# A change to a kernel

A Trainium2 kernel in Tile. Each change is traced through the code before it is run; then its result is given, and at the end why.

## The inputs

From the reference program:

~~~python
D_MODEL = 1024
BATCH = 1
SEQ = 1024
DEPTH = 2
BRANCH_W = D_MODEL // 2
N_BRANCHES = 3
POOL_WINDOWS = (2, 4, 8, 16)
POOL_GROUPS = 4
POOL_GROUP_W = BRANCH_W // POOL_GROUPS
RET_HEADS = 4
RET_HEAD_DIM = BRANCH_W // RET_HEADS
RET_CHUNK = 128
ROPE_BASE = 10000.0
RWKV_HEAD_DIM = 64
RWKV_HEADS = BRANCH_W // RWKV_HEAD_DIM
RWKV_W_LORA = 64
RWKV_A_LORA = 64
RWKV_SHIFT_W = 3 * BRANCH_W + RWKV_W_LORA + RWKV_A_LORA
IN_SPLIT_SIZES = (BRANCH_W, BRANCH_W, BRANCH_W, BRANCH_W, BRANCH_W, BRANCH_W,
                  RWKV_SHIFT_W, BRANCH_W, N_BRANCHES * D_MODEL)
D_IN = sum(IN_SPLIT_SIZES)
NORM_EPS = 1e-6
RET_NORM_EPS = 1e-5
RWKV_NORM_EPS = 64e-5
kernel_name = "hybrid_pool_retention_rwkv7_gated_parallel"
_drawn_inputs = setup_inputs
def setup_inputs(seed: int = 0) -> dict:
    key = jax.random.key(seed)
    ks = jax.random.split(key, 24)
    L, D, W = DEPTH, D_MODEL, BRANCH_W
    nrm = jax.random.normal
    f32 = jnp.float32
    return {
        "x": nrm(ks[0], (BATCH, SEQ, D), f32),
        "c": nrm(ks[1], (BATCH, D), f32),
        "positions": jnp.broadcast_to(jnp.arange(SEQ, dtype=jnp.int32), (BATCH, SEQ)),
        "norm_g": 1.0 + 0.05 * nrm(ks[2], (L, D), f32),
        "w_ada": 0.5 * D ** -0.5 * nrm(ks[3], (L, D, 3 * D), f32),
        "b_ada": 0.01 * nrm(ks[4], (L, 3 * D), f32),
        "w_in": D ** -0.5 * nrm(ks[5], (L, D, D_IN), f32),
        "pool_w": POOL_GROUP_W ** -0.5 * nrm(ks[6], (L, POOL_GROUPS, POOL_GROUP_W, POOL_GROUP_W), f32),
        "pool_scale": 1.0 + 0.1 * nrm(ks[7], (L, W), f32),
        "ret_norm_g": 1.0 + 0.05 * nrm(ks[8], (L, W), f32),
        "rwkv_shift_mu": jax.random.uniform(ks[9], (L, RWKV_SHIFT_W), f32),
        "rwkv_w0": jax.random.uniform(ks[10], (L, W), f32, -6.0, 1.0),
        "rwkv_w2": 0.5 * RWKV_W_LORA ** -0.5 * nrm(ks[11], (L, RWKV_W_LORA, W), f32),
        "rwkv_a0": 0.1 * nrm(ks[12], (L, W), f32),
        "rwkv_a2": 0.5 * RWKV_A_LORA ** -0.5 * nrm(ks[13], (L, RWKV_A_LORA, W), f32),
        "rwkv_k_k": 0.85 + 0.05 * nrm(ks[14], (L, W), f32),
        "rwkv_k_a": 1.0 + 0.05 * nrm(ks[15], (L, W), f32),
        "rwkv_r_k": 0.1 * nrm(ks[16], (L, RWKV_HEADS, RWKV_HEAD_DIM), f32),
        "rwkv_ln_w": 1.0 + 0.05 * nrm(ks[17], (L, W), f32),
        "rwkv_ln_b": 0.01 * nrm(ks[18], (L, W), f32),
        "w_branch": W ** -0.5 * nrm(ks[19], (L, N_BRANCHES, W, D), f32),
        "w_out": D ** -0.5 * nrm(ks[20], (L, D, D), f32),
        "final_g": 1.0 + 0.05 * nrm(ks[21], (D,), f32),
    }
def setup_inputs(seed=0):
    import zlib
    import numpy as np
    out = dict(_drawn_inputs(seed))
    spreads = {}
    factors = {'b_ada': 4.673,
     'pool_scale': 3.8,
     'ret_norm_g': 7.291,
     'rwkv_w2': 7.6,
     'rwkv_a0': 8.0,
     'rwkv_k_k': 4.199,
     'rwkv_k_a': 4.306,
     'rwkv_ln_w': 6.786,
     'rwkv_ln_b': 46.861}
    for name, (base, spread) in spreads.items():
        noise = np.random.default_rng([zlib.crc32(name.encode()), seed]).standard_normal(out[name].shape)
        drawn = base * np.exp(spread * noise) if base else spread * noise
        out[name] = __import__('jax').numpy.asarray(drawn.astype(out[name].dtype))
    for name, factor in factors.items():
        out[name] = (out[name] * factor).astype(out[name].dtype)
    return out
~~~

## The kernel

This version passes the check below. Parts that the changes do not touch are left out, as marked.

~~~python
import math
from collections import deque
from contextlib import ExitStack
import concourse.bass as bass
import concourse.tile as tile
from concourse import mybir
from concourse._compat import with_exitstack
F32 = mybir.dt.float32
F32R = mybir.dt.float32r
I32 = mybir.dt.int32
AF = mybir.ActivationFunctionType
ALU = mybir.AluOpType
PSUM = bass.MemoryType.PSUM
DRAM = bass.MemoryType.DRAM
P = 128
D = 1024
T = 1024
L = 2
W = 512
HF = 512
NKT = D // P
# ... lines 22 to 27 stand in the diff
RWKV_EPS = 64e-5
VEC = {}
_n = 0
for _k, _c in (
    ("norm_g", 8), ("b_ada", 24), ("pool_scale", 4), ("ret_g", 4), ("mu_k", 4),
    ("mu_r", 4), ("mu_v", 4), ("mu_l", 1), ("w0", 4), ("a0", 4), ("k_k", 4),
    ("k_a", 4), ("r_k", 4), ("ln_w", 4), ("ln_b", 4), ("final_g", 8),
# ... lines 35 to 38 left out
CST = {}
# ... lines 40 to 67 left out
def trunk_kernel(ctx, tc, xT, cvec, pos, vecs, consts, w_ada, w_all, pool_w, lora_w, out):
    nc = tc.nc
    cp = ctx.enter_context(tc.tile_pool(name="cp", bufs=1))
    hp_ = ctx.enter_context(tc.tile_pool(name="hb", bufs=32))
    wp = ctx.enter_context(tc.tile_pool(name="wp", bufs=2))
    gp = ctx.enter_context(tc.tile_pool(name="gp", bufs=1))
    rp = ctx.enter_context(tc.tile_pool(name="rp", bufs=4))
    tp = ctx.enter_context(tc.tile_pool(name="tp", bufs=4))
    sp = ctx.enter_context(tc.tile_pool(name="sp", bufs=2))
    ps_a = ctx.enter_context(tc.tile_pool(name="psa", bufs=3, space=PSUM))
    ps_m = ctx.enter_context(tc.tile_pool(name="psm", bufs=2, space=PSUM))
    ps_c = ctx.enter_context(tc.tile_pool(name="psc", bufs=2, space=PSUM))
    dp = ctx.enter_context(tc.tile_pool(name="dp", bufs=1, space=DRAM))
    uid = [0]
    def nm(s):
        uid[0] += 1
        return f"{s}_{uid[0]}"
    def slot(tag, n, w=HF):
        def f(s, dt=F32):
            return tp.tile([P, w], dt, tag=tag, name=nm(s), bufs=n)
# ... lines 88 to 97 stand in the diff
        return ps_m.tile([P, HF], F32, tag="mx", name=nm(s))
    def hb(s):
        return hp_.tile([P, HF], F32R, tag="hb", name=nm(s))
    def r8(s):
        return rp.tile([P, 2048], F32, tag="r8", name=nm(s))
    cst = cp.tile([P, NCST], F32, name="cst")
    nc.sync.dma_start(out=cst, in_=consts)
    def cs(k, n=None):
        o = CST[k]
        return cst[:, o : o + n] if n else cst[:, o : o + 1]
    ident = cs("ident", 128)
# ... lines 109 to 117 left out
    mod = [cp.tile([P, 24], F32, name=f"mod{l}") for l in range(L)]
    acoef = [cp.tile([P, 8], F32, name=f"acoef{l}") for l in range(L)]
# ... lines 120 to 126 left out
    def vv(l, k, i):
        o = VEC[k] + i
        return vec[l][:, o : o + 1]
# ... lines 130 to 132 left out
    def ada(l, j):
        acc = [t_lt("ada_acc") for _ in range(2)]
        for kt in range(NKT):
            for h in range(2):
                w = mo("wada")
                nc.sync.dma_start(out=w, in_=w_ada[l, j, kt, h])
                if kt == 0:
                    nc.vector.tensor_scalar_mul(acc[h], w, cact[:, 0:1])
                else:
# ... lines 142 to 151 stand in the diff
                start=True,
                stop=True,
            )
        o = VEC["b_ada"] + 8 * j
        nc.vector.tensor_tensor(
            mod[l][:, 8 * j : 8 * j + 8], ps[:, 0:8], vec[l][:, o : o + 8], op=ALU.add
        )
        if j == 1:
            g = VEC["norm_g"]
            nc.vector.scalar_tensor_tensor(
# ... lines 162 to 174 stand in the diff
    rope_d = dp.tile([2, 2, P, HF], F32, name="rope_d")
# ... lines 176 to 184 stand in the diff
            pi = t_mo("posi", I32)[:, 0:HF]
            nc.sync.dma_start(out=pi, in_=pos[:, s].to_broadcast([P, HF]))
            ang = mo("ang")
# ... lines 188 to 198 stand in the diff
            nc.vector.tensor_tensor(n, n, m, op=ALU.add)
            for a in (n, ang):
                nc.vector.tensor_scalar(a, a, PI_F, -PI_F, op0=ALU.min, op1=ALU.max)
            nc.scalar.activation(n, n, AF.Sin)
            nc.scalar.activation(ang, ang, AF.Sin)
# ... lines 204 to 229 stand in the diff
    def wprep(big=False):
        if wnext[0] >= len(wlist):
# ... lines 232 to 234 left out
        if big:
            t = r8("wbig")
        parts = []
        for j in range(2):
            if big:
                o = j * D
                hi, lo = t[:, o : o + HF].bitcast(F32R), t[:, o + HF : o + D].bitcast(F32R)
            else:
                hi = wp.tile([P, HF], F32R, tag="wh", name=nm("wh"), bufs=3)
                lo = wp.tile([P, HF], F32R, tag="wl", name=nm("wl"), bufs=3)
            raw = wp.tile([P, HF], F32, tag="wr", name=nm("wr"), bufs=3)
            nc.sync.dma_start(out=raw, in_=w_all[l, i, j])
            split(raw, hi, lo)
            parts.append((hi, lo))
        wready.append((ORDER[i], parts))
    def wget(item):
        it, parts = wready.popleft()
        assert it == item, (it, item)
        return parts
    def mm3(ps, w, rhs, start, stop):
        whi, wlo = w
# ... lines 256 to 315 stand in the diff
        for h in range(2):
            ux = u[h]
            cur, step = ux, 1
            while step < w:
                nxt = t_mo("pt")
                lo = 2 * step - 1
                nc.gpsimd.tensor_tensor(
                    nxt[:, lo:XW], cur[:, lo:XW], cur[:, lo - step : XW - step], op=ALU.add
                )
                cur = nxt
                step *= 2
            d = mo("pd")
            nc.vector.scalar_tensor_tensor(
                d, cur[:, 16:XW], 1.0 / w, ux[:, 16:XW], op0=ALU.mult, op1=ALU.subtract
            )
            if h == 0:
# ... lines 332 to 346 stand in the diff
        nc.vector.tensor_reduce(mean, y3, axis=mybir.AxisListType.X, op=ALU.add)
        nc.vector.tensor_scalar_mul(mean, mean, 1.0 / w)
        yc = tile_("yc")
        yc3 = yc.rearrange("p (n w) -> p n w", w=w)
        nc.vector.tensor_tensor(
            yc3, y3, mean.unsqueeze(2).to_broadcast([P, n, w]), op=ALU.subtract
        )
        sq = tile_("ysq")
        nc.scalar.square(sq, yc)
        var = sp.tile([P, n], F32, tag="vr", name=nm("vr"))
# ... lines 357 to 359 left out
        nc.scalar.activation(var, var, AF.Sqrt, bias=eps, scale=1.0 / w)
        nc.vector.reciprocal(var, var)
        nc.vector.tensor_tensor(yc3, yc3, var.unsqueeze(2).to_broadcast([P, n, w]), op=ALU.mult)
        return yc
    def ret_task(l, hd, qT, kT, vT, sg):
        gC = math.exp(math.log1p(-(2.0 ** (-5.0 - hd))) * 128)
        dm = cs("causal", P).unsqueeze(1).to_broadcast([P, 4, P])
        hc = lambda k: cst[:, CST[k] + hd : CST[k] + hd + 1]
        tl, rg, eps_rh = hc("tail"), hc("rowg"), hc("reps")
        v3 = lambda t: t.rearrange("p (c n) -> p c n", n=P)
        prev = None
        for h in range(2):
# ... lines 372 to 422 stand in the diff
        BK = r8("BK").rearrange("p (c j t) -> p c j t", j=2, t=CH)
        G = gp.tile([P, 32, P], F32, tag="G", name=nm("G"))
        BKt = r8("BKt").rearrange("p (c n) -> p c n", n=P)
        Z = r8("Z").rearrange("p (c n) -> p c n", n=P)
        pc = sp.tile([P, 16], F32, tag="pc", name=nm("pc"))
# ... lines 428 to 543 stand in the diff
            q = slice(32 * b, 32 * b + 32)
            nc.vector.transpose(
# ... lines 546 to 552 stand in the diff
            n = 31 - i
            pr = tm[:, 0 : n * i].rearrange("p (t s) -> p t s", s=i)
            nc.vector.tensor_tensor(
                pr,
                M3[:, i + 1 :, i : i + 1].to_broadcast([64, n, i]),
                M3[:, i : i + 1, 0:i].to_broadcast([64, n, i]),
# ... lines 559 to 621 stand in the diff
                y = t_ri("y")
# ... lines 623 to 679 stand in the diff
            nc.gpsimd.memset(am[:, 0:1], 0.0)
        else:
            nc.vector.tensor_copy(am[:, 0:1], am_prev[:, HF : HF + 1])
        nc.vector.scalar_tensor_tensor(
            dst, ps, omu[l][:, mui : mui + 1], am[:, 0:HF], op0=ALU.mult, op1=ALU.add
# ... lines 685 to 691 stand in the diff
        nc.vector.tensor_tensor(dst, ps, cos, op=ALU.mult)
# ... lines 693 to 711 stand in the diff
        nc.sync.dma_start(out=lw, in_=lora_w[l])
        pw = cp.tile([P, W], F32, tag="pw", name=f"pw{l}")
        nc.sync.dma_start(out=pw, in_=pool_w[l])
        hs = h_cur
        st = {}
        ams = {}
        def evac(item, ps, h):
            kind = item[0]
            if kind == "lora":
                d = t_lt("lt")
                st.setdefault("lt", [None, None])[h] = d
                ams["lora"] = shift_evac(l, 12, ps, h, ams.get("lora"), d)
                nc.scalar.activation(d[0:64, :], d[0:64, :], AF.Tanh)
            elif kind in ("k", "r", "v"):
                i = item[1]
# ... lines 727 to 745 stand in the diff
                nc.scalar.activation(s, ps, AF.Silu)
                nc.vector.scalar_tensor_tensor(o, o, vv(l, "ln_b", i), s, op0=ALU.add, op1=ALU.mult)
                nc.sync.dma_start(out=od[l][2, i, h], in_=o)
            elif kind == "pu":
                u = t_mi("pu")
                pv = st.setdefault(item, [None, None])
                if h == 0:
                    nc.gpsimd.memset(u[:, 0:16], 0.0)
                else:
                    nc.gpsimd.tensor_copy(u[:, 0:16], pv[0][:, HF : HF + 16])
                pv[h] = u
                nc.scalar.copy(u[:, 16 : HF + 16], ps)
            elif kind in ("pg", "rg"):
                s = mi("silu")
                nc.scalar.activation(s, ps, AF.Silu)
                st.setdefault(item, [None, None])[h] = s
# ... lines 762 to 772 stand in the diff
                rotary(ps, h, d)
            elif kind == "rv":
                d = mi("rv")
                st.setdefault(item, [None, None])[h] = d
                nc.scalar.copy(d, ps)
# ... lines 778 to 782 left out
        def in_tile2(ws):
            pss = [acc_ps(), acc_ps()]
            for j in range(2):
                for h in range(2):
                    mm3(pss[h], ws[j], hs[h][4 * j : 4 * j + 4], j == 0, j == 1)
# ... lines 788 to 793 stand in the diff
                evac(it, in_tile(ws, h), h)
        idx = 3
        while ORDER[idx][0] != "gate":
            it = ORDER[idx]
            ws = wget(it)
            wprep()
# ... lines 800 to 808 stand in the diff
        def split_o(G, row, kt, o, h):
            hi = G[:, kt * T + h * HF : kt * T + (h + 1) * HF].bitcast(F32R)
            lo = mi("olo").bitcast(F32R)
            split(o, hi, lo)
            row.append((hi, lo))
        def new_o():
            return gp.tile([P, 32, P], F32, tag="G", name=nm("oG")).rearrange("p a b -> p (a b)")
        def load_o(n):
            res = []
            G = new_o()
            for kt in range(4):
# ... lines 820 to 827 left out
        while ORDER[idx][0] != "out":
# ... lines 829 to 842 left out
            else:
# ... lines 844 to 847 left out
                for d in (d0, d0 + 1):
                    for h in range(2):
# ... lines 850 to 854 left out
                        if n == 0:
                            nc.vector.tensor_tensor(m, ps, s, op=ALU.mult)
                        else:
                            nc.vector.tensor_tensor(s, ps, s, op=ALU.mult)
                            nc.gpsimd.tensor_tensor(m, m, s, op=ALU.add)
                        merged[d][h] = m
                if n == 2 and d0 >= 4:
                    for d in range(0, 6) if d0 == 4 else (6, 7):
                        for h in range(2):
                            a, b = hb("mhi"), hb("mlo")
                            split(merged[d][h], a, b)
# ... lines 866 to 874 stand in the diff
                ws = wget(it)
                left = len(ORDER) - 1 - idx
                for _ in range(1 if left else 3):
                    wprep(big=not left)
                xr = (t_ri if h else mi)("xres")
                src = xT if l == 0 else xd[0]
                nc.sync.dma_start(out=xr, in_=src[d, h])
                ps = acc_ps()
                for j in range(2):
                    mm3(ps, ws[j], [merged[k][h] for k in range(4 * j, 4 * j + 4)], j == 0, j == 1)
                nc.vector.scalar_tensor_tensor(
                    xr, ps, mod[l][:, 16 + d : 17 + d], xr, op0=ALU.mult, op1=ALU.add
# ... lines 887 to 903 stand in the diff
    f = lambda k: np.ascontiguousarray(np.asarray(inputs[k]))
    arr = {}
    x = f("x").reshape(T, D)
    arr["xT"] = np.ascontiguousarray(x.T.reshape(8, P, 2, HF).transpose(0, 2, 1, 3))
    arr["cvec"] = np.ascontiguousarray(f("c").reshape(8, P).T)
    arr["pos"] = f("positions").reshape(1, T)
    col = lambda a, n: a.reshape(L, n, P).transpose(0, 2, 1)
    mu = f("rwkv_shift_mu")
    fg = np.broadcast_to(f("final_g")[None], (L, D))
# ... lines 913 to 989 left out
~~~

## The check

Each version is built for the chip and then run in the instruction-level simulator with its race detector on. The run must end, and the outputs must be finite and agree with the reference within bounds. A version can fail by a data race, a semaphore race, a deadlock, NaN or inf, wrong values, a read of memory that it has not written, or a refusal by the build. The simulator fills memory that was never written with NaN and refuses most reads of bytes that still belong to an earlier tile. Tile gives a tile its slot at its first write; tiles of one tag take their slots in the order in which the code first writes them, while other ready work may be reordered; a deadlock over slots is found when the kernel is built. The race detector takes semaphore waits and drains, with what follows from them, as order. Queue order serves between TensorE's matmuls and transposes, except in the row-tile case below; on another engine it does not order a compute instruction's write after an earlier compute instruction's read, whatever the distance. It also counts as data races, when nothing orders them, two engines on one PSUM bank and 32-partition quadrant, reads included; two matmuls from different row tiles of one tiling mode into one bank and quadrant; and two Pool instructions in which different Q7 cores both read or both write the same 16 partitions, the cores being counted from each operand's start partition. A wait on an engine's compute instruction covers its earlier compute instructions. Most reads of SBUF or PSUM bytes last written under another tensor's name are refused, padding included.

## Change 1, to the kernel above

~~~diff
--- before.py
+++ after.py
@@ -22,6 +22,7 @@
 WINDOWS = (2, 4, 8, 16)
 RH = 4
 CH = 64
+LAT = 1.0
 KAPPA = math.exp(-0.5)
 NORM_EPS = 1e-6
 RET_EPS = 1e-5
@@ -88,10 +89,12 @@
         return f
     t_rk = slot("rk", 4)
     t_lt = slot("lt", 2)
-    t_ri = slot("ri", 8)
+    t_ri = slot("ri", 7)
     t_mi = slot("mi", 8, HF + 16)
-    t_mo = slot("mo", 6, HF + 64)
-    t_vp = slot("vp", 2, HF + CH)
+    t_mo = slot("mo", 4, HF + 64)
+    t_vp = slot("vp", 2)
+    t_am = slot("am", 2, HF + 4)
+    t_cs = slot("cs", 2)
     mi = lambda s: t_mi(s)[:, 0:HF]
     mo = lambda s: t_mo(s)[:, 0:HF]
     def mx(s):
@@ -142,10 +145,10 @@
                     nc.vector.scalar_tensor_tensor(
                         acc[h], w, cact[:, kt : kt + 1], acc[h], op0=ALU.mult, op1=ALU.add
                     )
-            yield
+            yield 4000
         ps = mx("adaps")
         for m in range(8):
-            nc.tensor.matmul(
+            mmul(
                 ps[:, m : m + 1],
                 lhsT=acc[m // 4][:, (m % 4) * P : (m % 4 + 1) * P],
                 rhs=cs("ones"),
@@ -162,13 +165,6 @@
                 acoef[l], mod[l][:, 8:16], 1.0, vec[l][:, g : g + 8], op0=ALU.add, op1=ALU.mult
             )
         yield
-    def drain(*names):
-        while any(lanes[n] for n in names):
-            for n in names:
-                advance(n)
-    def finish(task):
-        while task in lanes["rwkv"]:
-            advance("rwkv")
     def run(gen):
         for _ in gen:
             pass
@@ -176,9 +172,12 @@
     def rope_tables():
         MAGIC = 12582912.0
         TWO_PI = 2.0 * math.pi
-        c1 = 6.28125
-        c2 = float.fromhex("0x1.fb5p-10")
-        c3 = TWO_PI - c1 - c2
+        cw, left = [], TWO_PI
+        for _ in range(3):
+            e = 2.0 ** (math.frexp(left)[1] - 8)
+            cw.append(math.floor(left / e) * e)
+            left -= cw[-1]
+        cw.append(left)
         PI_F = 3.1415925
         for h in range(2):
             s = slice(h * HF, (h + 1) * HF)
@@ -188,11 +187,12 @@
             nc.vector.tensor_copy(ang, pi)
             nc.vector.tensor_scalar_mul(ang, ang, cs("freq"))
             n = mo("nrot")
-            nc.vector.tensor_scalar(n, ang, 1.0 / TWO_PI, MAGIC, op0=ALU.mult, op1=ALU.add)
-            nc.vector.tensor_scalar_sub(n, n, MAGIC)
-            for cc in (c1, c2, c3):
-                nc.vector.scalar_tensor_tensor(ang, n, -cc, ang, op0=ALU.mult, op1=ALU.add)
-            yield
+            for big in (4096.0, 1.0):
+                nc.vector.tensor_scalar(n, ang, 1.0 / (TWO_PI * big), MAGIC, op0=ALU.mult, op1=ALU.add)
+                nc.vector.tensor_scalar_sub(n, n, MAGIC)
+                for cc in cw:
+                    nc.vector.scalar_tensor_tensor(ang, n, -cc * big, ang, op0=ALU.mult, op1=ALU.add)
+                yield 6000
             m = mo("over")
             nc.vector.tensor_scalar_add(n, ang, math.pi / 2)
             nc.vector.tensor_scalar(m, n, math.pi, -TWO_PI, op0=ALU.is_gt, op1=ALU.mult)
@@ -204,26 +204,51 @@
             nc.vector.tensor_scalar_mul(ang[64:128, :], ang[64:128, :], -1.0)
             nc.sync.dma_start(out=rope_d[0, h], in_=n)
             nc.sync.dma_start(out=rope_d[1, h], in_=ang)
-            yield
+            yield 6000
     xd = [dp.tile([8, 2, P, HF], F32, name=f"xd{l}") for l in range(1)]
     od = [dp.tile([3, 4, 2, P, HF], F32, name=f"od{l}") for l in range(L)]
-    lanes = {"rwkv": deque(), "mix": deque(), "ada": deque()}
-    rate = {"rwkv": 1.4, "mix": 0.7, "ada": 0.3}
-    credit = {k: 0.0 for k in lanes}
+    names = ("norm", "post", "rwkv", "mix", "ada")
+    lanes = {k: deque() for k in names}
+    due = {k: 0.0 for k in names}
+    clock = [0.0]
     def advance(k):
         q = lanes[k]
         if not q:
             return False
         try:
-            next(q[0])
+            dt = next(q[0])
         except StopIteration:
             q.popleft()
+            dt = 0.0
+        due[k] = max(due[k], clock[0]) + LAT * (dt or 0.0)
         return True
     def pump():
-        for k in lanes:
-            credit[k] = min(credit[k] + rate[k], 3.0) if lanes[k] else 0.0
-            while credit[k] >= 1.0 and advance(k):
-                credit[k] -= 1.0
+        for k in names:
+            while lanes[k] and due[k] <= clock[0] and advance(k):
+                pass
+    def drain(*ks):
+        while any(lanes[k] for k in ks):
+            for k in ks:
+                if lanes[k]:
+                    clock[0] = max(clock[0], due[k])
+                    advance(k)
+    def finish(k, task):
+        while task in lanes[k]:
+            clock[0] = max(clock[0], due[k])
+            advance(k)
+    def add(k, task):
+        if not lanes[k]:
+            due[k] = clock[0]
+        lanes[k].append(task)
+        return task
+    def mmul(out, lhsT, rhs, start=True, stop=True, **kw):
+        n = rhs.free_size()
+        fast = rhs.dtype == F32R
+        clock[0] += max(n, lhsT.free_size() if n > 1 else 16) / 2.4 * (1 if fast else 4)
+        nc.tensor.matmul(out, lhsT=lhsT, rhs=rhs, start=start, stop=stop, **kw)
+    def trans(out, in_):
+        clock[0] += 107.0
+        nc.tensor.transpose(out, in_, ident)
     wlist = [(l, i) for l in range(L) for i in range(len(ORDER))]
     wready = deque()
     wnext = [0]
@@ -256,60 +281,68 @@
         for k in range(4):
             rh, rl = rhs[k]
             for j, (a, b) in enumerate(((whi, rh), (whi, rl), (wlo, rh))):
-                nc.tensor.matmul(
+                mmul(
                     ps,
-                    lhsT=a[:, k * P : (k + 1) * P],
-                    rhs=b,
+                    a[:, k * P : (k + 1) * P],
+                    b,
                     start=(start and k == 0 and j == 0),
                     stop=(stop and k == 3 and j == 2),
                 )
-            if k % 2 == 1:
                 pump()
     def acc_ps():
         return ps_a.tile([P, HF], F32, tag="acc", name=nm("acc"))
     def split(src, hi, lo):
         nc.scalar.copy(hi, src)
         nc.gpsimd.tensor_tensor(lo, src, hi.bitcast(F32), op=ALU.subtract)
-    def token_rstd(xs, h):
-        acc = t_lt("ssum")
-        for kt in range(NKT):
-            if kt == 0:
-                nc.scalar.square(acc, xs[kt])
-            else:
-                sq = mo("sq")
-                nc.scalar.square(sq, xs[kt])
-                nc.vector.tensor_tensor(acc, acc, sq, op=ALU.add)
+    def sq_acc(acc, x, first):
+        if first:
+            nc.scalar.square(acc, x)
+        else:
+            sq = mo("sq")
+            nc.scalar.square(sq, x)
+            nc.vector.tensor_tensor(acc, acc, sq, op=ALU.add)
+    def rstd_task(acc, res):
         ps = mx("ssps")
         for j in range(4):
-            nc.tensor.matmul(
-                ps[:, j : j + 1], lhsT=acc[:, j * P : (j + 1) * P], rhs=cs("ones"), start=True, stop=True
-            )
+            mmul(ps[:, j : j + 1], acc[:, j * P : (j + 1) * P], cs("ones"))
         rn = sp.tile([P, 4], F32, tag="rn", name=nm("rn"))
         nc.scalar.activation(rn, ps[:, 0:4], AF.Sqrt, bias=eps_n, scale=1.0 / D)
         nc.vector.reciprocal(rn, rn)
+        yield 2500
         bc = mx("rbc")
         for j in range(4):
-            nc.tensor.matmul(
-                bc[:, j * P : (j + 1) * P],
-                lhsT=rn[:, j : j + 1].to_broadcast([P, P]),
-                rhs=ident,
-                start=True,
-                stop=True,
-            )
-        return bc
-    def make_h(l, xs, h):
-        bc = token_rstd(xs, h)
-        res = []
+            mmul(bc[:, j * P : (j + 1) * P], rn[:, j : j + 1].to_broadcast([P, P]), ident)
+        res.append(bc)
+    def norm_task(l, xs, acc, res, wait):
+        yield wait
+        box = []
+        yield from rstd_task(acc, box)
         for kt in range(NKT):
-            nc.vector.tensor_tensor(xs[kt], xs[kt], bc, op=ALU.mult)
-            nc.scalar.activation(
-                xs[kt], xs[kt], AF.Identity, bias=mod[l][:, kt : kt + 1], scale=acoef[l][:, kt : kt + 1]
-            )
-            hi, lo = hb("hhi"), hb("hlo")
-            nc.vector.tensor_copy(hi, xs[kt])
-            nc.gpsimd.tensor_tensor(lo, xs[kt], hi.bitcast(F32), op=ALU.subtract)
-            res.append((hi, lo))
-        return res
+            nc.vector.tensor_tensor(xs[kt], xs[kt], box[0], op=ALU.mult)
+            affine(l, kt, xs[kt], res)
+        yield 0
+    def final_task(xs, acc, h):
+        yield 2500
+        box = []
+        yield from rstd_task(acc, box)
+        for d in range(8):
+            nc.vector.scalar_tensor_tensor(
+                xs[d], xs[d], vv(0, "final_g", d), box[0], op0=ALU.mult, op1=ALU.mult
+            )
+            nc.sync.dma_start(out=out[d, h], in_=xs[d])
+        yield 0
+    def affine(l, kt, x, res):
+        nc.scalar.activation(
+            x, x, AF.Identity, bias=mod[l][:, kt : kt + 1], scale=acoef[l][:, kt : kt + 1]
+        )
+        hi, lo = hb("hhi"), hb("hlo")
+        if kt % 2:
+            nc.scalar.copy(hi, x)
+            nc.vector.tensor_tensor(lo, x, hi.bitcast(F32), op=ALU.subtract)
+        else:
+            nc.vector.tensor_copy(hi, x)
+            nc.gpsimd.tensor_tensor(lo, x, hi.bitcast(F32), op=ALU.subtract)
+        res.append((hi, lo))
     def pool_task(l, g, u, sg, pw):
         w = WINDOWS[g]
         XW = HF + 16
@@ -332,15 +365,15 @@
                 o = CST["cnt"] + 16 * g
                 nc.vector.tensor_tensor(d[:, 0:w], cur[:, 16 : 16 + w], cst[:, o : o + w], op=ALU.mult)
                 nc.vector.tensor_tensor(d[:, 0:w], d[:, 0:w], ux[:, 16 : 16 + w], op=ALU.subtract)
-            yield
+            yield 1500 + 1400 * int(math.log2(w))
             ps = mx("pps")
-            nc.tensor.matmul(ps, lhsT=pw[:, g * P : (g + 1) * P], rhs=d, start=True, stop=True)
+            mmul(ps, lhsT=pw[:, g * P : (g + 1) * P], rhs=d, start=True, stop=True)
             o = mo("po")
             nc.vector.scalar_tensor_tensor(
                 o, ps, vv(l, "pool_scale", g), sg[h], op0=ALU.mult, op1=ALU.mult
             )
             nc.sync.dma_start(out=od[l][0, g, h], in_=o)
-            yield
+            yield 1500
     def layer_norm(y, n, w, eps, tile_):
         y3 = y.rearrange("p (n w) -> p n w", w=w)
         mean = sp.tile([P, n], F32, tag="mn", name=nm("mn"))
@@ -372,51 +405,51 @@
             cl = lambda t, c: t[:, c * P : (c + 1) * P]
             ps = mx("rs")
             for c in range(4):
-                nc.tensor.matmul(cl(ps, c), lhsT=cl(kT[h], c), rhs=cl(qT[h], c), start=True, stop=True)
+                mmul(cl(ps, c), lhsT=cl(kT[h], c), rhs=cl(qT[h], c), start=True, stop=True)
             sm = mo("rsm")
             nc.vector.scalar_tensor_tensor(v3(sm), v3(ps), rg, dm, op0=ALU.mult, op1=ALU.mult)
-            yield
+            yield 1300
             ps = mx("rkt")
             for c in range(4):
-                nc.tensor.transpose(cl(ps, c), cl(kT[h], c), ident)
+                trans(cl(ps, c), cl(kT[h], c))
             kt = mo("rkt")
             nc.scalar.activation(kt, ps, AF.Copy, scale=tl)
             ps = mx("rvt")
             for c in range(4):
-                nc.tensor.transpose(cl(ps, c), cl(vT[h], c), ident)
+                trans(cl(ps, c), cl(vT[h], c))
             vt = mo("rvt")
             nc.scalar.copy(vt, ps)
-            yield
+            yield 1500
             kv = mx("rkv")
             for c in range(4):
-                nc.tensor.matmul(cl(kv, c), lhsT=cl(kt, c), rhs=cl(vt, c), start=True, stop=True)
+                mmul(cl(kv, c), lhsT=cl(kt, c), rhs=cl(vt, c), start=True, stop=True)
             R = []
             for c in range(4):
                 R.append(prev)
-                nx = sp.tile([P, P], F32, tag="R", name=nm("R"), bufs=5)
+                nx = sp.tile([P, P], F32, tag="R", name=nm("R"), bufs=4)
                 if prev is None:
                     nc.vector.tensor_copy(nx, cl(kv, c))
                 else:
                     nc.vector.scalar_tensor_tensor(nx, prev, gC, cl(kv, c), op0=ALU.mult, op1=ALU.add)
                 prev = nx
-            yield
+            yield 1800
             ops = mx("ro")
             for c in range(4):
-                nc.tensor.matmul(
+                mmul(
                     cl(ops, c), lhsT=cl(sm, c), rhs=cl(vt, c), start=True, stop=R[c] is None
                 )
                 if R[c] is not None:
-                    nc.tensor.matmul(cl(ops, c), lhsT=cl(qT[h], c), rhs=R[c], start=False, stop=True)
-            yield
+                    mmul(cl(ops, c), lhsT=cl(qT[h], c), rhs=R[c], start=False, stop=True)
+            yield 1500
             yn = layer_norm(ops, 4, P, eps_rh, mo)
-            yield
+            yield 4200
             ps = mx("rot")
             for c in range(4):
-                nc.tensor.transpose(cl(ps, c), cl(yn, c), ident)
+                trans(cl(ps, c), cl(yn, c))
             ob = mo("rob")
             nc.vector.scalar_tensor_tensor(ob, ps, vv(l, "ret_g", hd), sg[h], op0=ALU.mult, op1=ALU.mult)
             nc.sync.dma_start(out=od[l][1, hd, h], in_=ob)
-            yield
+            yield 1500
     def rwkv_task(l, hp, kT, rT, vp, lt, lw):
         hc = slice(hp * P, (hp + 1) * P)
         AR = r8("AR").rearrange("p (c j t) -> p c j t", j=2, t=CH)
@@ -428,116 +461,98 @@
         c3 = lambda t: t.rearrange("p (c t) -> p c t", t=CH)
         one64 = cs("ones").to_broadcast([P, CH])
         rm = cs("rmask", P).unsqueeze(1).to_broadcast([P, 4, P])
+        jt = lambda t, rows, c: t[rows, c, :, :].rearrange("p j t -> p (j t)")
         bvs = []
         for h in range(2):
             cr = slice(8 * h, 8 * h + 8)
             ps = mx("lw")
-            nc.tensor.matmul(ps, lhsT=lw[0:64, hc], rhs=lt[h][0:64, :], start=True, stop=True)
+            mmul(ps, lw[0:64, hc], lt[h][0:64, :])
             sg = t_ri("sg")
             nc.scalar.activation(sg, ps, AF.Sigmoid, bias=vv(l, "w0", hp))
+            yield 400
             ps = mx("la")
-            nc.tensor.matmul(ps, lhsT=lw[64:128, hc], rhs=lt[h][64:128, :], start=True, stop=True)
+            mmul(ps, lw[64:128, hc], lt[h][64:128, :])
             aT = t_ri("aT")
             nc.scalar.activation(aT, ps, AF.Sigmoid, bias=vv(l, "a0", hp))
             sq = t_ri("ksq")
             nc.scalar.activation(sq, kT[h], AF.Square, scale=vv(l, "k_k", hp))
-            yield
             Lc = t_ri("Lc")
             for c in range(8):
                 cc = slice(c * CH, (c + 1) * CH)
                 nc.vector.tensor_tensor_scan(Lc[:, cc], one64, sg[:, cc], 0.0, op0=ALU.mult, op1=ALU.add)
+            yield 2800
             nps = mx("nps")
             for j in range(4):
-                nc.tensor.matmul(
-                    nps[:, 2 * j : 2 * j + 2],
-                    lhsT=sq[:, j * P : (j + 1) * P],
-                    rhs=cs("bone2", 2),
-                    start=True,
-                    stop=True,
-                )
+                mmul(nps[:, 2 * j : 2 * j + 2], sq[:, j * P : (j + 1) * P], cs("bone2", 2))
             rn = sp.tile([P, 8], F32, tag="krn", name=nm("krn"))
             nc.scalar.activation(rn, nps[:, 0:8], AF.Sqrt)
             nc.vector.tensor_scalar_max(rn, rn, 1e-12)
             nc.vector.reciprocal(rn, rn)
-            yield
+            rx = sq
+            nc.vector.tensor_copy(
+                rx.rearrange("p (a b) -> p a b", b=64), rn.unsqueeze(2).to_broadcast([P, 8, 64])
+            )
             Ep = sg
             nc.scalar.activation(Ep, Lc, AF.Exp, scale=-KAPPA)
             nc.scalar.activation(Lc, Lc, AF.Exp, scale=KAPPA)
             Em = Lc
-            rx = sq
-            nc.vector.tensor_copy(
-                rx.rearrange("p (a b) -> p a b", b=64), rn.unsqueeze(2).to_broadcast([P, 8, 64])
-            )
+            yield 3500
             bc = mx("kbc")
             for j in range(4):
-                nc.tensor.matmul(
-                    bc[:, j * P : (j + 1) * P],
-                    lhsT=rx[:, j * P : (j + 1) * P],
-                    rhs=ident,
-                    start=True,
-                    stop=True,
-                )
+                trans(bc[:, j * P : (j + 1) * P], rx[:, j * P : (j + 1) * P])
             kkn = t_ri("kkn")
             nc.vector.scalar_tensor_tensor(kkn, kT[h], vv(l, "k_k", hp), bc, op0=ALU.mult, op1=ALU.mult)
-            yield
             k3, E3 = c3(kkn), c3(Ep)
+            nc.gpsimd.tensor_tensor(BK[:, cr, 0, :], k3, c3(aT), op=ALU.mult)
             nc.vector.scalar_tensor_tensor(
                 AR[:, cr, 0, 1:CH], k3[:, :, 1:CH], -1.0, E3[:, :, 0 : CH - 1], op0=ALU.mult, op1=ALU.mult
             )
             nc.vector.tensor_scalar_mul(AR[:, cr, 0, 0:1], k3[:, :, 0:1], -1.0)
             nc.vector.tensor_tensor(AR[:, cr, 1, :], c3(rT[h]), E3, op=ALU.mult)
             nc.vector.tensor_copy(pc[:, 8 * h : 8 * h + 8], E3[:, :, CH - 1])
-            yield
-            nc.gpsimd.tensor_tensor(kkn, kkn, aT, op=ALU.mult)
-            nc.vector.tensor_tensor(BK[:, cr, 0, :], k3, c3(Em), op=ALU.mult)
+            nc.vector.tensor_tensor(BK[:, cr, 0, :], BK[:, cr, 0, :], c3(Em), op=ALU.mult)
             nc.vector.tensor_scalar(
                 aT, aT, vv(l, "k_a", hp), oka[l][:, hp : hp + 1], op0=ALU.mult, op1=ALU.add
             )
             nc.vector.tensor_tensor(aT, aT, kT[h], op=ALU.mult)
             nc.vector.tensor_tensor(BK[:, cr, 1, :], c3(aT), c3(Em), op=ALU.mult)
-            yield
             rk = sq
             nc.vector.scalar_tensor_tensor(rk, rT[h], vv(l, "r_k", hp), aT, op0=ALU.mult, op1=ALU.mult)
+            yield 2500
+            ps = mx("vt")
+            for c in range(4):
+                trans(ps[:, c * P : (c + 1) * P], vp[h][:, c * P : (c + 1) * P])
+            for par in range(2):
+                nc.scalar.copy(
+                    Z[64:128, 8 * h + par : 8 * h + 8 : 2, :],
+                    ps[64 * par : 64 * par + 64, :].rearrange("p (c n) -> p c n", n=P),
+                )
+            yield 1500
             ps = mx("bon")
-            nc.tensor.matmul(ps, lhsT=cs("bone", P), rhs=rk, start=True, stop=True)
+            mmul(ps, cs("bone", P), rk)
             bv = t_ri("bv")
-            nc.vector.tensor_tensor(bv, ps, vp[h][:, CH:], op=ALU.mult)
+            nc.vector.tensor_tensor(bv, ps, vp[h], op=ALU.mult)
             bvs.append(bv)
-            yield
+            yield 1300
             for q in range(2):
-                ps = mx("vt")
+                ps = mx("bt")
+                c0 = 8 * h + 4 * q
                 for c in range(4):
-                    o = (4 * q + c) * CH
-                    nc.tensor.transpose(ps[:, c * P : (c + 1) * P], vp[h][:, o : o + P], ident)
-                c0 = 8 * h + 4 * q
-                nc.scalar.copy(Z[64:128, c0 : c0 + 4, :], ps[64:128, :].rearrange("p (c n) -> p c n", n=P))
-                ps = mx("bt")
-                for c in range(4):
-                    nc.tensor.transpose(
-                        ps[:, c * P : (c + 1) * P],
-                        BK[:, c0 + c, :, :].rearrange("p j t -> p (j t)"),
-                        ident,
-                    )
+                    trans(ps[:, c * P : (c + 1) * P], jt(BK, slice(0, P), c0 + c))
                 nc.scalar.copy(BKt[:, c0 : c0 + 4, :], ps.rearrange("p (c n) -> p c n", n=P))
-                yield
+                yield 1300
             for q in range(2):
                 for hd in range(2):
                     rows = slice(64 * hd, 64 * hd + 64)
                     c0 = 8 * h + 4 * q
                     ps = mx("g")
                     for j in range(4):
-                        nc.tensor.matmul(
-                            ps[:, j * P : (j + 1) * P],
-                            lhsT=BK[rows, c0 + j, :, :].rearrange("p j t -> p (j t)"),
-                            rhs=AR[rows, c0 + j, :, :].rearrange("p j t -> p (j t)"),
-                            start=True,
-                            stop=True,
-                        )
+                        mmul(ps[:, j * P : (j + 1) * P], jt(BK, rows, c0 + j), jt(AR, rows, c0 + j))
                     u0 = 16 * hd + c0
                     nc.vector.tensor_tensor(
                         G[:, u0 : u0 + 4, :], ps.rearrange("p (u n) -> p u n", n=P), rm, op=ALU.mult
                     )
-                yield
+                    yield 1300
         MT = r8("MT")
         M, T1 = MT[0:64, 0:1024], MT[0:64, 1024:2048]
         for b in range(2):
@@ -546,7 +561,7 @@
                 out=M[q, :].rearrange("p (t s) -> p t s", s=32),
                 in_=G[q, :, q].rearrange("p u t -> p t u"),
             )
-        yield
+        yield 2400
         M3 = M.rearrange("p (t s) -> p t s", s=32)
         tm = sp.tile([64, 256], F32, tag="tm", name=nm("tm"), bufs=1)
         for i in range(1, 31):
@@ -559,63 +574,54 @@
                 op=ALU.mult,
             )
             nc.vector.tensor_tensor(M3[:, i + 1 :, 0:i], M3[:, i + 1 :, 0:i], pr, op=ALU.add)
-            if i % 3 == 0:
-                yield
+            yield 2 * (180 + 1.04 * n * i)
         nc.vector.memset(M[:, 0:1024:33], 1.0)
+        T13 = T1[0:32, :].rearrange("p (u s) -> p u s", s=32)
+        nc.vector.transpose(
+            out=T13.rearrange("p u s -> p s u"), in_=M[0:32, :].rearrange("p (t s) -> p s t", s=32)
+        )
         for b in range(2):
             q = slice(32 * b, 32 * b + 32)
             nc.vector.transpose(
                 out=G[q, :, q].rearrange("p u t -> p t u"), in_=M[q, :].rearrange("p (t s) -> p t s", s=32)
             )
-        T13 = T1[0:32, :].rearrange("p (u s) -> p u s", s=32)
-        nc.vector.transpose(
-            out=T13.rearrange("p u s -> p s u"), in_=M[0:32, :].rearrange("p (t s) -> p s t", s=32)
-        )
-        yield
+        yield 4500
         for q in range(2):
             ps = mx("m1")
             for u in range(16):
                 uu = 16 * q + u
-                nc.tensor.matmul(
-                    ps[32:64, u * 32 : u * 32 + 32],
-                    lhsT=G[0:32, uu, 32:64],
-                    rhs=T13[:, uu, :],
-                    start=True,
-                    stop=True,
-                )
+                mmul(ps[32:64, u * 32 : u * 32 + 32], G[0:32, uu, 32:64], T13[:, uu, :])
+                if u % 4 == 3:
+                    yield 200
             nc.scalar.copy(T1[32:64, q * HF : (q + 1) * HF], ps[32:64, :])
-            yield
+        yield 600
         for q in range(2):
             ps = mx("m2")
             for u in range(16):
                 uu = 16 * q + u
-                nc.tensor.matmul(
-                    ps[0:32, u * 32 : u * 32 + 32],
-                    lhsT=T1[32:64, uu * 32 : uu * 32 + 32],
-                    rhs=G[32:64, uu, 32:64],
-                    start=True,
-                    stop=True,
-                )
+                mmul(ps[0:32, u * 32 : u * 32 + 32], T1[32:64, uu * 32 : uu * 32 + 32], G[32:64, uu, 32:64])
+                if u % 4 == 3:
+                    yield 200
             nc.scalar.copy(
                 G[0:32, 16 * q : 16 * q + 16, 32:64], ps[0:32, :].rearrange("p (u s) -> p u s", s=32)
             )
-            yield
+        yield 600
         AV = MT[0:64, :]
         for q in range(4):
             ps = mx("av")
             for j in range(8):
                 c, hd = 4 * q + j // 2, j % 2
-                nc.tensor.matmul(
+                mmul(
                     ps[0:64, j * 64 : j * 64 + 64],
-                    lhsT=G[64:128, 16 * hd + c, 0:64],
-                    rhs=Z[64:128, c, 64 * hd : 64 * hd + 64],
-                    start=True,
-                    stop=True,
+                    G[64:128, 16 * hd + c, 0:64],
+                    Z[64:128, c, 64 * hd : 64 * hd + 64],
                 )
+                if j % 4 == 3:
+                    yield 200
             nc.scalar.copy(AV[:, q * HF : (q + 1) * HF], ps[0:64, :])
-            yield
-        S = sp.tile([P, P], F32, tag="S", name=nm("S"), bufs=3)
+        S = sp.tile([P, P], F32, tag="S", name=nm("S"), bufs=2)
         nc.gpsimd.memset(S, 0.0)
+        yield 800
         for c in range(16):
             par = c % 2
             if c % 8 == 0:
@@ -623,57 +629,49 @@
             PM = sp.tile([P, P], F32, tag="PM", name=nm("PM"))
             nc.gpsimd.tensor_scalar_mul(PM, cs("bone", P), pc[:, c : c + 1])
             cy = ps_c.tile([P, HF], F32, tag="cy", name=nm("cy"))
-            nc.tensor.matmul(
-                cy[:, 0:P],
-                lhsT=AR[:, c, :, :].rearrange("p j t -> p (j t)"),
-                rhs=S,
-                start=True,
-                stop=True,
-            )
+            mmul(cy[:, 0:P], jt(AR, slice(0, P), c), S)
             X = sp.tile([64, P], F32, tag="X", name=nm("X"))
             nc.vector.tensor_tensor(X, cy[0:64, 0:P], AV[:, c * P : (c + 1) * P], op=ALU.add)
-            yield
+            yield 700
             ch = ps_c.tile([P, HF], F32, tag="ch", name=nm("ch"), bufs=1)
             for hd in range(2):
                 cols = slice(64 * hd, 64 * hd + 64)
-                nc.tensor.matmul(
-                    ch[0:64, cols], lhsT=G[0:64, 16 * hd + c, 0:64], rhs=X[:, cols], start=True, stop=True
-                )
+                mmul(ch[0:64, cols], G[0:64, 16 * hd + c, 0:64], X[:, cols])
             nc.vector.tensor_copy(Z[0:64, c, :], ch[0:64, 0:P])
-            yield
-            nc.tensor.matmul(ch[:, P : 2 * P], lhsT=BKt[:, c, :], rhs=Z[:, c, :], start=True, stop=True)
-            Sn = sp.tile([P, P], F32, tag="S", name=nm("S"), bufs=3)
+            yield 700
+            mmul(ch[:, P : 2 * P], BKt[:, c, :], Z[:, c, :])
+            Sn = sp.tile([P, P], F32, tag="S", name=nm("S"), bufs=2)
             nc.vector.tensor_tensor(Sn, ch[:, P : 2 * P], S, op=ALU.add)
             nc.vector.tensor_tensor(Sn, Sn, PM, op=ALU.mult)
+            yield 400
             for hd in range(2):
                 cols = slice(64 * hd, 64 * hd + 64)
-                nc.tensor.matmul(
+                mmul(
                     cy[64:128, cols],
-                    lhsT=G[:, 16 * hd + c, 64:128],
-                    rhs=Z[:, c, cols],
+                    G[:, 16 * hd + c, 64:128],
+                    Z[:, c, cols],
                     start=False,
-                    stop=True,
                     skip_group_check=True,
                 )
             o = (c % 8) // 2 * P
             nc.scalar.copy(y[64 * par : 64 * par + 64, o : o + P], cy[64:128, 0:P])
             S = Sn
-            yield
+            yield 400
             if c % 8 == 7:
                 h = c // 8
                 yn = layer_norm(y, 8, 64, eps_w, t_ri)
-                yield
-                ps = mx("yt")
-                for j in range(4):
-                    nc.tensor.transpose(ps[:, j * P : (j + 1) * P], yn[:, j * P : (j + 1) * P], ident)
-                ob = t_ri("wob")
-                nc.vector.scalar_tensor_tensor(
-                    ob, ps, vv(l, "ln_w", hp), bvs[h], op0=ALU.mult, op1=ALU.add
-                )
-                nc.sync.dma_start(out=od[l][2, hp, h], in_=ob)
-                yield
+                add("post", rwkv_post(l, hp, h, yn, bvs[h]))
+    def rwkv_post(l, hp, h, yn, bv):
+        yield 5000
+        ps = mx("yt")
+        for j in range(4):
+            trans(ps[:, j * P : (j + 1) * P], yn[:, j * P : (j + 1) * P])
+        ob = t_ri("wob")
+        nc.vector.scalar_tensor_tensor(ob, ps, vv(l, "ln_w", hp), bv, op0=ALU.mult, op1=ALU.add)
+        nc.sync.dma_start(out=od[l][2, hp, h], in_=ob)
+        yield 100
     def shift_evac(l, mui, ps, h, am_prev, dst):
-        am = t_mo("am")
+        am = t_am("am")
         o = VEC["mu_k"] + mui
         nc.scalar.activation(am[:, 1 : HF + 1], ps, AF.Copy, scale=vec[l][:, o : o + 1])
         if h == 0:
@@ -685,7 +683,7 @@
         )
         return am
     def rotary(ps, h, dst):
-        cos, sin = mo("cos"), mo("sin")
+        cos, sin = t_cs("cos"), t_cs("sin")
         nc.sync.dma_start(out=cos, in_=rope_d[0, h])
         nc.sync.dma_start(out=sin, in_=rope_d[1, h])
         t = mo("rot")
@@ -693,19 +691,31 @@
         nc.vector.tensor_tensor(t[0:64, :], ps[64:128, :], sin[64:128, :], op=ALU.mult)
         nc.vector.tensor_tensor(t[64:128, :], ps[0:64, :], sin[0:64, :], op=ALU.mult)
         nc.gpsimd.tensor_tensor(dst, dst, t, op=ALU.add)
-    for j in (0, 1):
-        run(ada(0, j))
-    h_cur = [None, None]
-    for h in range(2):
+    def load_x(h):
         xs = []
+        acc = t_rk("ssum")
         for kt in range(NKT):
             xt = (t_ri if h else mi)("x")
             nc.sync.dma_start(out=xt, in_=xT[kt, h])
+            sq_acc(acc, xt, kt == 0)
             xs.append(xt)
-        h_cur[h] = make_h(0, xs, h)
+        return xs, acc
+    h_cur = [[], []]
+    ntask = [None, None]
+    box = []
+    xs, acc = load_x(0)
+    run(rstd_task(acc, box))
+    for kt in range(NKT):
+        nc.vector.tensor_tensor(xs[kt], xs[kt], box[0], op=ALU.mult)
+    for j in (0, 1):
+        run(ada(0, j))
+    for kt in range(NKT):
+        affine(0, kt, xs[kt], h_cur[0])
     for _ in range(3):
         wprep(big=True)
-    lanes["mix"].append(rope_tables())
+    xs, acc = load_x(1)
+    ntask[1] = add("norm", norm_task(0, xs, acc, h_cur[1], 0))
+    add("mix", rope_tables())
     late_ada = [(0, 2)] + [(1, j) for j in range(3)]
     for l in range(L):
         lw = cp.tile([P, W], F32, tag="lw", name=f"lw{l}")
@@ -727,19 +737,17 @@
                 mui = {"k": 0, "r": 4, "v": 8}[kind] + i
                 if kind == "v":
                     d = t_vp("vp")
-                    nc.gpsimd.memset(d[:, 0:CH], 0.0)
-                    dst = d[:, CH:]
                 else:
                     d = t_rk(kind)
-                    dst = d
                 st.setdefault(item, [None, None])[h] = d
-                ams[item] = shift_evac(l, mui, ps, h, ams.get(item), dst)
+                ams[item] = shift_evac(l, mui, ps, h, ams.get(item), d)
                 if kind == "v" and h == 1:
                     st[("task", i)] = rwkv_task(l, i, st[("k", i)], st[("r", i)], st[("v", i)], st["lt"], lw)
-                    lanes["rwkv"].append(st[("task", i)])
+                    add("rwkv", st[("task", i)])
             elif kind == "wg":
                 i = item[1]
-                finish(st[("task", i)])
+                finish("rwkv", st[("task", i)])
+                drain("post")
                 o = mo("ol")
                 nc.sync.dma_start(out=o, in_=od[l][2, i, h])
                 s = mo("wsg")
@@ -762,11 +770,9 @@
                 if h == 1:
                     i = item[1]
                     if kind == "pg":
-                        lanes["mix"].append(pool_task(l, i, st[("pu", i)], st[item], pw))
+                        add("mix", pool_task(l, i, st[("pu", i)], st[item], pw))
                     else:
-                        lanes["mix"].append(
-                            ret_task(l, i, st[("rq", i)], st[("rk", i)], st[("rv", i)], st[item])
-                        )
+                        add("mix", ret_task(l, i, st[("rq", i)], st[("rk", i)], st[("rv", i)], st[item]))
             elif kind in ("rq", "rk"):
                 d = mi(kind)
                 st.setdefault(item, [None, None])[h] = d
@@ -788,6 +794,8 @@
             return pss
         first = [(ORDER[i], wget(ORDER[i])) for i in range(3)]
         for h in range(2):
+            if ntask[h] is not None:
+                finish("norm", ntask[h])
             for it, ws in first:
                 if h == 1 and it == first[0][0]:
                     wprep()
@@ -800,9 +808,9 @@
             for h, ps in enumerate(in_tile2(ws)):
                 evac(it, ps, h)
             idx += 1
-        drain("rwkv", "mix")
+        drain("rwkv", "post", "mix")
         while late_ada:
-            lanes["ada"].append(ada(*late_ada.pop(0)))
+            add("ada", ada(*late_ada.pop(0)))
         merged = None
         osplit = None
         gates = {}
@@ -866,9 +874,11 @@
                             merged[d][h] = (a, b)
             idx += 1
         drain("ada")
-        h_next = [None, None]
+        h_next = [[], []]
+        ntask = [None, None]
         for h in range(2):
             xs = []
+            acc = t_rk("ssum")
             for d in range(8):
                 it = ORDER[idx]
                 assert it == ("out", d, h)
@@ -887,17 +897,14 @@
                 )
                 if l + 1 < L:
                     nc.sync.dma_start(out=xd[0][d, h], in_=xr)
+                sq_acc(acc, xr, d == 0)
                 xs.append(xr)
                 idx += 1
             if l + 1 < L:
-                h_next[h] = make_h(l + 1, xs, h)
+                ntask[h] = add("norm", norm_task(l + 1, xs, acc, h_next[h], 2500))
             else:
-                bc = token_rstd(xs, h)
-                for d in range(8):
-                    nc.vector.scalar_tensor_tensor(
-                        xs[d], xs[d], vv(0, "final_g", d), bc, op0=ALU.mult, op1=ALU.mult
-                    )
-                    nc.sync.dma_start(out=out[d, h], in_=xs[d])
+                add("norm", final_task(xs, acc, h))
+        drain("norm") if l + 1 == L else None
         h_cur = h_next
 def _pack(inputs):
     import numpy as np
~~~

### Trace

1. The hunks in order.
 - `LAT` is a new scalar.
 - Tags: `ri` 8 to 7, `mo` 6 to 4, `vp` loses its 64-column pad, `am` and `cs` are new with 2 slots each.
 - `ada` yields costs and calls `mmul`; `drain` and `finish` move and change.
 - `rope_tables` gets a longer reduction.
 - Lanes run on a modelled clock, with new `norm` and `post` lanes.
 - `mm3` pumps after each k.
 - `token_rstd`/`make_h` become `sq_acc`, `rstd_task`, `norm_task`, `final_task`, `affine`.
 - Pool and retention change yields; `R` goes from 5 slots to 4.
 - `rwkv_task` is reordered: `vp` is transposed without the pad, AV and m1/m2 yield more often, `S` drops from 3 to 2, and the post step is split off.
 - The prologue uses `load_x`; the output stage accumulates `ssum` in tag `rk` and queues the norm.

2. Names and control flow. `drain`, `finish`, `add`, `mmul` and `trans` are closures defined in the kernel body before the prologue runs, so `run(ada(0, j))` finds `mmul`. Does the clock lanes' loop end? `while lanes[k] and due[k] <= clock[0] and advance(k)` stops when a cost is added or the queue empties, and generators are finite. No task calls `mm3`, so `pump` never re-enters a running generator. Closed.

3. Prologue, half 0. `load_x(0)` draws `xt` from `mi`, tag `mi`, 8 slots, for kt 0..7: eight tiles in eight slots. `acc = t_rk("ssum")` is one of four `rk` slots. `sq_acc` writes `acc` first by `nc.scalar.square(acc, x)` and later takes `sq` from `mo`, freed after each add. `run(rstd_task(acc, box))` then makes `bc`, and the multiply by `box[0]` follows before `ada` asks for its own `mx` tile. `affine` reads `mod[0]` and `acoef[0]`, written by the two `ada` runs just above it. Eight tiles fit eight slots, so half 0 is sound.

4. Prologue, half 1. The call is `xs, acc = load_x(1)`, and `xt = (t_ri if h else mi)("x")` now picks `t_ri`, that is tag `ri`, `slot("ri", 7)`. Does half 1 fit? By hand:
 - kt=0: `nc.sync.dma_start(out=xt, in_=xT[0, 1])` takes slot 1; `square(acc, xt)` reads it; `xs` keeps it.
 - kt=3: fourth slot; square into `sq`, add into `acc`.
 - kt=6: seventh slot. All seven are taken.
 - kt=7: the DMA is the first write of the eighth `ri` tile and needs a slot.

 No earlier `ri` tile exists: half 0 used `mi`, and `rope_tables` is queued afterwards. So the seven slots belong to xs[0]..xs[6].

5. Can any of the seven be released before kt=7's DMA? A slot goes back only after the tile's last accessor. xs[0] is passed into `norm_task(0, xs, acc, h_cur[1], 0)`, which does `nc.vector.tensor_tensor(xs[kt], xs[kt], box[0], op=ALU.mult)` and then `affine(l, kt, xs[kt], res)`, whose `hi` and `lo` read x again. The squares are therefore not the last accesses of any of the tiles.

6. Could the scheduler move that norm work ahead of the eighth DMA, since ready work may be reordered? The multiply needs `box[0]`, which is `bc`. That comes from `rn`, which comes from `ps`, filled by `mmul(ps[:, j : j + 1], acc[:, j * P : (j + 1) * P], cs("ones"))`. `acc` at that point includes the add of kt=7's square, and that square reads the eighth tile. The chain closes: eighth DMA waits for a slot; a slot waits for the multiply and `affine` on one of xs[0]..xs[6]; those wait for `bc`; `bc` waits for `acc`; `acc` waits for the eighth DMA. No order of the instructions opens it, and no other tag supplies the slot.

7. Is the eighth tile really of the same tag? `slot(tag, n, w)` builds every tile with `tag=tag, bufs=n`, and `t_ri` is the only maker of `ri` shown. `name=nm(s)` differs per tile but does not change the tag. So seven slots is the whole supply.

8. The same count returns in the output stage: `xr = (t_ri if h else mi)("xres")` for d 0..7 at h=1, each kept in `xs` until `norm_task` or `final_task` multiplies by `box[0]`, which again needs all eight in `acc`. That is a second instance, in both layers.

9. The remaining slot cuts, briefly. `rwkv_task` itself peaks in `ri` at `sg`, `aT`, `sq`, `Lc`, `kkn` plus one earlier `bv`: six. The new `bv` of half 1 comes after `aT`, `Lc`, `kkn` have had their last reads, so seven holds there. That count explains where 7 could have come from, but it does not cover the x tiles.

 `mo` at 4: rope holds `ang` and `n` across yields, plus `over` and `posi`; retention holds `sm`, `kt`, `vt`, with `kt` dead after `rkv`. The mix lane runs one task at a time, and the in-line uses such as `rot` are released in the same call. It fits.

 `R` at 4: at half 1 `R[0]` is the previous half's last tile, with three new ones used and a fourth written. That is five tiles, all before the `ro` matmuls: `R = [prev, nx0, nx1, nx2]`, and nx3 is written at c=3 while `prev`, nx0, nx1, nx2 are still to be read by `mmul(cl(ops, c), lhsT=cl(qT[h], c), rhs=R[c], ...)`. Do those `ro` reads depend on nx3? They depend on `sm`, `vt`, `qT`, `R[c]`, not on nx3. With first writes in tag order only among `R` tiles, the TensorE reads may go ahead of the VectorE write, so this one is not a certain cycle on the printed lines.

 `S` at 2: `Sn` is written while S is read, S is then dropped; two suffice.

10. Value places. The `vt` rewrite copies `ps[64*par:...]` into `Z[64:128, 8*h+par : 8*h+8 : 2]`: transposed block c holds chunks 2c and 2c+1, and the stride-2 slice has four entries for four blocks. It matches. `trans(bc..., rx...)` replaces a product with `ident` and gives the same transpose. `BK[:, cr, 0, :]` is written by GpSimd with kkn times a and then by VectorE with `Em`, which is the old product. No wrong value shows.

11. Weighing. The `ri` cycle of steps 4 to 6 is certain on every schedule and arises in the prologue, before anything reaches the simulator; step 8 repeats it. The `R` count is only possible. Slots are given at the first write and a cycle over them is found when the kernel is built, so the forecast is a deadlock over the `ri` tag, reported at build: eight live x tiles against seven slots.

Verdict before the run: it deadlocks (chance of passing: 3 in 100).

### Result

The version deadlocked.

~~~text
DeadlockException: Deadlock detected!
Tile x_97_398 (needed by I-399, InstDMACopy from kernel.py::699) is waiting for a slot of tag 'ri' of pool 'tp' (bufs=7); all of that tag's slots are held by x_84_365, x_85_368, x_87_373, x_89_378, x_91_383, x_93_388, x_95_393.
Tile lw1_10470 (needed by I-10471, InstDMACopy from kernel.py::722) is waiting for a slot of tag 'lw' of pool 'cp' (bufs=1); all of that tag's slots are held by lw0_403.
Tile pw1_10472 (needed by I-10473, InstDMACopy from kernel.py::724) is waiting for a slot of tag 'pw' of pool 'cp' (bufs=1); all of that tag's slots are held by pw0_405.
Tile wr_191_923 (needed by I-924, InstDMACopy from kernel.py::271) is waiting for a slot of tag 'wr' of pool 'wp' (bufs=3); all of that tag's slots are held by wr_155_728, wr_164_794, wr_167_800.
Tile wh_153_726 (needed by I-730, InstTensorCopy from kernel.py::295) is waiting for a slot of tag 'wh' of pool 'wp' (bufs=3); all of that tag's slots are held by wh_131_588, wh_134_594, wh_150_720.
Tile am_130_584 (needed by I-586, InstMemset from kernel.py::678) is waiting for a slot of tag 'am' of pool 'tp' (bufs=2); all of that tag's slots are held by am_123_506, am_126_543.
If the tiles on a line above must be live at the same time, raise bufs= for their tag or give some of them another tag.
  line 992, in kernel: with tile.TileContext(nc) as tc:
~~~

## Trying a fix

Steps 4 to 6 found the `ri` cycle: `x_97_398` waits while seven x tiles hold tag `ri`. The `am` line is a second fault. The first three items are all evacuated for h=0 before any for h=1. `am_123_506` and `am_126_543` must live until their h=1 copies of column `HF`, but the h=1 `am` tiles come after `am_130_584` in tag order. Two slots cannot serve three carried tiles plus a new one. The `lw`, `pw`, `wr` and `wh` lines are likely work queued behind these two. This repair takes eight `ri` slots, also for `xres`, and holds no whole tile for one column. Space looks tight by the printed tiles, so the carry goes to a small tile and the then short-lived `am` tiles share the two `cs` slots, which pays for the eighth `ri` slot.

~~~diff
--- before.py
+++ after.py
@@ -90,9 +90,9 @@
     t_rk = slot("rk", 4)
     t_lt = slot("lt", 2)
-    t_ri = slot("ri", 7)
+    t_ri = slot("ri", 8)
     t_mi = slot("mi", 8, HF + 16)
     t_mo = slot("mo", 4, HF + 64)
     t_vp = slot("vp", 2)
-    t_am = slot("am", 2, HF + 4)
+    t_am = slot("cs", 2, HF + 4)
     t_cs = slot("cs", 2)
     mi = lambda s: t_mi(s)[:, 0:HF]
@@ -121,4 +121,5 @@
     mod = [cp.tile([P, 24], F32, name=f"mod{l}") for l in range(L)]
     acoef = [cp.tile([P, 8], F32, name=f"acoef{l}") for l in range(L)]
+    amc = [cp.tile([P, 16], F32, name=f"amc{l}") for l in range(L)]
     omu = [cp.tile([P, 13], F32, name=f"omu{l}") for l in range(L)]
     oka = [cp.tile([P, 4], F32, name=f"oka{l}") for l in range(L)]
@@ -677,6 +678,7 @@
         if h == 0:
             nc.gpsimd.memset(am[:, 0:1], 0.0)
+            nc.vector.tensor_copy(amc[l][:, mui : mui + 1], am[:, HF : HF + 1])
         else:
-            nc.vector.tensor_copy(am[:, 0:1], am_prev[:, HF : HF + 1])
+            nc.vector.tensor_copy(am[:, 0:1], amc[l][:, mui : mui + 1])
         nc.vector.scalar_tensor_tensor(
             dst, ps, omu[l][:, mui : mui + 1], am[:, 0:HF], op0=ALU.mult, op1=ALU.add
~~~

Eight x tiles meet eight `ri` slots, and each `am` tile now dies inside its own `shift_evac` call, since the carried column has its own place: `mui` runs over 0 to 12, one per item. Giving up two `am` slots returns about 4 KiB per partition, against 2 KiB for `ri` and little for `amc`. The main risk is a later slot cycle in `mo` at 4 or `R` at 4, which this deadlock could have hidden; the counts leave both open but not forced. Chance of passing: 68 in 100.

The patched version passed the check.

The run confirms that both slot cycles are gone and that `mo` at 4 and `R` at 4 do not deadlock; it was not made on a chip. The patch cures the fault. It gives up the cut of `ri` to 7 and the separate slots of `am`, which now waits its turn with the rotary tiles. `return am` and the `am_prev` argument are left without use and could go. That eight `ri` slots would not fit without the sharing is not proven. `ORDER` is among the left-out lines: that all three first items go through `shift_evac` is inferred from the `am` line, which names two held tiles and a third that waits at the `memset` of h=0.

## Why change 1 failed

A slot is held until the last access to its tile, so a tag needs as many slots as tiles that must live at once, counting a later tile that must be written before an earlier one can be released. The rule comes from the way Tile gives slots at first write, in code order within a tag. Before the change, eight `ri` slots covered the x tiles, and six `mo` slots covered the carried `am` tiles.

On a chip. The build stops while the instructions are being ordered, so no program exists and nothing reaches a chip.

The trace in hindsight. Steps 4 to 6 decided it, and the message confirms their count. Step 1 is false on one point: with `if k % 2 == 1:` removed, `pump()` stands inside the loop over `j`, so `mm3` pumps after each matmul, three times for each k, and not once after each k. The `ri` verdict does not rest on it.

What is missing is a count for `am`. Step 1 lists "`am` and `cs` are new with 2 slots each", yet step 9, on the remaining slot cuts, never counts the `am` tiles kept from h=0 for h=1.

The doubt over `R` in step 9 is settled: the patched version keeps `bufs=4` and passes. Step 8's second `ri` instance is not in the message; the eighth slot serves `xres` as well.

To carry over. When a change cuts a tag's slots or moves tiles to a new tag, count the tiles that must stay live together, for example those whose last use waits for a reduction over all of them, and those kept from one half for the next.
